# Transformer stack with several token mixers, MLPs and per-layer embeddings

A Trainium2 kernel in raw Bass, and a series of changes to it. Each change is traced through the code, then its result is given.

The kernel runs a list of stages over 256 tokens of width 1024, keeping the residual `X` in SBUF, with each engine's instruction stream written out separately. Weights stream in as units of 2048 columns through a three-slot `raw` buffer; ScalarE makes the `w_hi` part, VectorE the `w_lo` part, and PE forms most products with a unit from three matmuls over a six-slot ring. In a projection, PE fills `bank(0)` and `bank(1)` for the two token tiles, ScalarE evacuates the first and VectorE the second, and their increments of `proj_free[0]` and `proj_free[1]` let PE write the banks again. GpSimd computes reciprocal root-mean-squares, applies causal masks and loads some rows. All cross-engine order comes from semaphores, most of whose expected counts `Signal.due` tracks per engine, with `Turn` adding the part that depends on a hardware loop's index.

## The inputs

The reference program's inputs, by name, type and shape:

~~~text
x: float32 [1, 256, 1024]
p: float32 [2, 1, 256, 256]
norm_ffn1: float32 [2, 1024]
w_ffn1_gu: float32 [2, 1024, 5632]
w_ffn1_down: float32 [2, 2816, 1024]
norm_mix: float32 [2, 1024]
w_qkv: float32 [1, 1024, 3072]
q_norm: float32 [1, 64]
k_norm: float32 [1, 64]
w_o: float32 [1, 1024, 1024]
w_pool_in: float32 [1, 1024, 1024]
w_pool_grp: float32 [1, 4, 256, 256]
pool_scale: float32 [1, 1024]
norm_ffn2: float32 [2, 1024]
w_ffn2_gu: float32 [2, 1024, 5632]
w_ffn2_down: float32 [2, 2816, 1024]
norm_ple: float32 [2, 1024]
w_ple_gate: float32 [2, 1024, 1024]
w_ple_proj: float32 [2, 256, 1024]
norm_g_2: float32 [2, 4, 1024]
mlp_w_up_2: float32 [2, 1024, 4096]
mlp_w_down_2: float32 [2, 4096, 1024]
nsa_w_in_2: float32 [1, 1024, 2608]
nsa_cmp_pos_2: float32 [1, 2, 32, 64]
nsa_cmp_w1_2: float32 [1, 2, 2048, 256]
nsa_cmp_w2_2: float32 [1, 2, 256, 64]
nsa_w_out_2: float32 [1, 1024, 1024]
fox_w_in_2: float32 [1, 1024, 3088]
fox_b_f_2: float32 [1, 16]
fox_w_out_2: float32 [1, 1024, 1024]
swa_w_in_2: float32 [0, 1024, 1280]
swa_b_in_2: float32 [0, 1280]
swa_sinks_2: float32 [0, 16]
swa_w_out_2: float32 [0, 1024, 1024]
swa_b_out_2: float32 [0, 1024]
~~~

## The kernel

This version passes the check below. Parts that the changes do not touch are left out, as marked.

~~~python
from contextlib import ExitStack
import numpy as np
import concourse.bass as bass
from concourse import mybir
P = 128
TOKENS, DM = 256, 1024
TT = TOKENS // P
KC = DM // P
HEADS, DH = 16, 64
PAIRS = HEADS // 2
SLOT_HEAD = (0, 2, 1, 3)
GROUPS = 4
HG = HEADS // GROUPS
PLE = 256
D_FF, D_MLP = 2816, 4096
FFN_BLOCKS = D_FF // 256
MLP_BLOCKS = D_MLP // 512
WINDOWS = (2, 4, 8, 16)
CMP_LEN, CMP_STRIDE = 32, 16
NCMP = (TOKENS - CMP_LEN) // CMP_STRIDE + 1
CPAD = 32
CMP_HID = 256
EPS = 1e-6
QSCALE = DH ** -0.5
NEG = -1e30
UNIT = 2048
RAW, RING = 3, 6
FFN_U = 3 * FFN_BLOCKS
MLP_U = 4 * MLP_BLOCKS
STAGES = [
# ... lines 31 to 34 left out
PAD_UNITS = RAW
CONST = {}
# ... lines 37 to 42 left out
NCONST = _at
COLS = {}
_at = 0
for _name, _n in [("gains", 12 * KC), ("q_gain", 1), ("k_gain", 1), ("cmp_pos", 2 * CMP_LEN // 2),
                  ("cmp_w2", 2 * 2 * DH), ("b_f", HEADS)]:
    COLS[_name] = (_at, _n)
    _at += _n
NCOLS = _at
QKV = 0
QT, KT = 6144, 8192
ACT_AT = 10240
NARENA = 11264
class Signal:
    def __init__(self, nc, ctx, name, free=0):
        self.sem = ctx.enter_context(nc.semaphore(name))
        self.free = free
        self.seen = {}
    def due(self, who, step=1, turn=None):
        v = self.seen.get(who, 0 if who == "pe" else self.free) + step
        self.seen[who] = v
        if turn is not None:
            v = v + turn.i * turn.each[self]
        return self.sem, v
class Turn:
    def __init__(self, i, each, units):
        self.i, self.each, self.units = i, each, units
def network_kernel(nc, stream, x_in, consts_in, cols_in, p_in, rows_in, count_in, out):
    f32, f32r = mybir.dt.float32, mybir.dt.float32r
    ALU, ACT, AX = mybir.AluOpType, mybir.ActivationFunctionType, mybir.AxisListType
    stages = STAGES
    starts, units_total = [], 0
    for _, n in stages:
        starts.append(units_total)
        units_total += n
    units_total += PAD_UNITS
    ctx = ExitStack()
    with ctx:
        def sb(name, cols, dt=f32):
            return ctx.enter_context(nc.sbuf_tensor(name, [P, cols], dt))
        raw = sb("raw", RAW * UNIT)
        w_hi, w_lo = sb("w_hi", RING * UNIT, f32r), sb("w_lo", RING * UNIT, f32r)
        X = sb("X", TT * DM)
# ... lines 85 to 91 left out
        ps = ctx.enter_context(nc.psum_tensor("ps", [P, 8 * 512], f32))
        def bank(b, a=0, n=512):
            return ps[:, b * 512 + a:b * 512 + a + n]
        def at(off, n):
            return arena[:, off:off + n]
# ... lines 97 to 99 left out
        def C(name, a=0, n=None):
            o, m = COLS[name]
            return cols[:, o + a:o + a + (m - a if n is None else n)]
        def xs(tok, a=0, n=DM):
            return X[:, tok * DM + a:tok * DM + a + n]
        def f(ap):
            return ap.bitcast(f32)
        def chunk(t, c, n=1):
            return t[:, c * TOKENS:(c + n) * TOKENS]
        def lhs(t, c, tok):
            return t[:, c * TOKENS + tok * P:c * TOKENS + (tok + 1) * P]
# ... lines 111 to 121 left out
        coefs = stat[:, 288:312]
        def S(name, free=0):
            return Signal(nc, ctx, name, free)
        const_in, x_in_done, row_in, out_done = S("const_in"), S("x_in_done"), S("row_in"), S("out_done")
# ... lines 126 to 148 left out
        split = {"act": 0, "dve": 0}
        def all_of(who, sigs, n):
            for s in sigs:
                s.due(who, n)
# ... lines 153 to 170 left out
        def _(pe):
            me = "pe"
            def unit_ready(u, t=None):
                pe.wait_ge(lo_done.sem, u + 1 + (t.i * t.units if t else 0))
            def three(dst, a_hi, a_lo, b_hi, b_lo, start, stop):
                nc.tensor.matmul(dst, a_hi, b_hi, start=start, stop=False, skip_group_check=True)
                nc.tensor.matmul(dst, a_hi, b_lo, start=False, stop=False, skip_group_check=True)
                return nc.tensor.matmul(dst, a_lo, b_hi, start=False, stop=stop, skip_group_check=True)
            def half_block(dst, tok, us, width, fresh, t, first):
                per = UNIT // width if len(us) == 2 else KC
                per = min(per, KC // len(us))
                for k in range(KC):
                    u = us[k // per]
                    if first and k % per == 0:
                        unit_ready(u, t)
                    if fresh and k % 2 == 0:
                        pe.wait_ge(*hT_ready.due(me))
                    a = (k % per) * width
                    yield k, three(dst, lhs(hT_hi, k, tok), lhs(hT_lo, k, tok), unit_cols(w_hi, u, a, width),
                                   unit_cols(w_lo, u, a, width), k == 0, k == KC - 1)
            def columns(us, free, full, width=512, fresh=False, t=None, between=None):
                for tok in range(TT):
                    if free is not None:
                        pe.wait_ge(*free[tok].due(me, turn=t))
                    for k, mm in half_block(bank(tok, 0, width), tok, us, width, fresh and tok == 0, t, tok == 0):
                        if tok == 0 and k == KC - 1:
                            mm.then_inc(full.sem, 1)
                        if tok == 1 and k % (KC // len(us)) == KC // len(us) - 1:
                            mm.then_inc(unit_used.sem, 1)
                    if tok == 0 and between:
                        between()
            def quarters(u, fresh, b0=4):
                for tok in range(TT):
                    for half in range(2):
                        us = [u + 2 * half, u + 2 * half + 1]
                        go = half_block(bank(b0 + 2 * tok + half), tok, us, 512, fresh and tok + half == 0, None, tok == 0)
                        for k, mm in go:
                            if k == KC - 1 and (tok, half) != (1, 1):
                                mm.then_inc(quarter_full.sem, 1)
                            elif tok == 1 and (k in (3, 7) or (half, k) == (1, 0)):
                                mm.then_inc(unit_used.sem, 1)
            def norm_transpose():
# ... lines 213 to 218 left out
            def mlp(u0, blocks, hc, turns, per_turn):
                step = 2 + hc // 2
                banks_t = hc // 2
                def hidden_transpose(t=None):
                    pe.wait_ge(*hid_ready.due(me, turn=t))
                    for tok in range(TT):
                        for c in range(hc):
# ... lines 226 to 229 left out
                def down(us, first, last, t=None):
                    for u in us:
                        unit_ready(u, t)
                    for _ in range(banks_t):
                        pe.wait_ge(*hidT_ready.due(me, turn=t))
                    for tok in range(TT):
                        for half in range(2):
# ... lines 237 to 246 left out
                def one(j, u, t=None):
                    if j:
                        pe.wait_ge(*hid_ready.due(me, turn=t))
                    columns([u, u + 1], None, gu_full, fresh=j == 0, t=t,
                            between=(lambda: hidden_transpose(t)) if j else None)
# ... lines 252 to 270 left out
            def qkv(u0):
                each = {proj_free[0]: 3, proj_free[1]: 3}
                for _ in range(4):
                    pe.wait_ge(*hT_ready.due(me))
                with pe.Fori(0, 2) as i:
                    t = Turn(i, each, 6)
                    for b in range(3):
                        columns([u0 + 2 * b, u0 + 2 * b + 1], proj_free, proj_full, t=t)
                for s, n in each.items():
                    s.due(me, n)
# ... lines 281 to 294 left out
            def A(b0, h, a, n):
                return ps[:, b0 * 512 + h * 256 + a:b0 * 512 + h * 256 + a + n]
            def stick(u0):
                qkv(u0)
                for sec in range(2):
                    for tok in range(TT):
                        if sec == 0:
                            pe.wait_ge(*qn_ready.due(me))
                        for p in range(PAIRS):
                            mm = nc.tensor.transpose(bank(4 * sec + p // 2, (p % 2) * TOKENS + tok * P, P),
                                                     at(QKV + sec * 2048 + tok * DM + p * P, P), ident)
                            if tok == 1 and p % 2 == 1:
                                mm.then_inc(qk_full.sem, 1)
                for _ in range(4):
                    pe.wait_ge(*tr_act.due(me))
                    pe.wait_ge(*tr_dve.due(me))
                def scores(g):
                    if g:
                        pe.wait_ge(*z_used.due(me))
                    for s in range(HG):
                        h = HG * g + SLOT_HEAD[s]
                        nc.tensor.matmul(A(0, s, 0, 256), head(KT, h, 0, P), head(QT, h), start=True, stop=True)
                        if s == 2:
                            pe.wait_ge(*even_done.due(me))
                        mm = nc.tensor.matmul(bank(2, s * P, P), head(KT, h, P, P), head(QT, h, P, P), start=True, stop=True)
                        if s == 1:
                            mm.then_inc(even_done.sem, 1)
                    mm.then_inc(z_full.sem, 1)
                def weigh(g):
                    pe.wait_ge(*nst_ready.due(me))
                    nA, nB = at(3072, 1024), at(ACT_AT, 512)
                    for b in range(2):
                        nc.tensor.matmul(bank(3 + b), K("after_neg"), nA[:, b * 512:(b + 1) * 512], start=True, stop=False, skip_group_check=True)
                        for s in (2 * b, 2 * b + 1):
                            nc.tensor.matmul(A(3, s, P, P), K("ones_neg"), nB[:, s * P:(s + 1) * P], start=False, stop=True, skip_group_check=True)
                    nc.tensor.matmul(bank(5), K("after_neg"), nB, start=True, stop=True).then_inc(after_full.sem, 1)
                    pe.wait_ge(*w_ready.due(me))
                    wA, wB = at(1536, 1024), at(2560, 512)
                    o = 6 + g % 2
                    for s in range(HG):
                        j = SLOT_HEAD[s]
                        h = HG * g + j
                        r, p = DH * (h % 2), (j // 2) * TOKENS
                        v0, v1 = at(QKV + 4096 + h * DH, DH), at(QKV + 4096 + DM + h * DH, DH)
                        nc.tensor.matmul(ps[r:r + DH, o * 512 + p:o * 512 + p + 256], v0, wA[:, s * 256:(s + 1) * 256], start=True, stop=False, skip_group_check=True)
                        mm = nc.tensor.matmul(ps[r:r + DH, o * 512 + p + P:o * 512 + p + 256], v1, wB[:, s * P:(s + 1) * P], start=False, stop=True, skip_group_check=True)
                    mm.then_inc(hT_full.sem, 1)
                for n in range(GROUPS + 1):
                    if n < GROUPS:
                        scores(n)
                    if n:
                        weigh(n - 1)
                quarters(u0 + 12, True)
# ... lines 348 to 405 left out
            def fox(u0):
# ... lines 407 to 426 left out
                for sec in range(2):
                    for tok in range(TT):
                        if sec == 0:
                            pe.wait_ge(*proj_free[tok].due("pe_all", 21))
                        for p in range(PAIRS):
                            mm = nc.tensor.transpose(bank(4 * sec + p // 2, (p % 2) * TOKENS + tok * P, P),
# ... lines 433 to 445 left out
            def nsa(u0):
                for _ in range(4):
                    pe.wait_ge(*hT_ready.due(me))
                for b in range(5):
                    columns([u0 + 2 * b, u0 + 2 * b + 1], proj_free, proj_full)
# ... lines 451 to 487 left out
                def hidc(kv, fc, a, n):
                    return at(5216 + (kv * 2 + fc) * 128 + a, n)
                for half in range(2):
                    for fc in range(2):
                        nc.tensor.matmul(ps[DH * half:DH * half + DH, 0:128], C("cmp_w2", fc * DH, DH), hidc(0, fc, 0, 128),
                                         start=fc == 0, stop=fc == 1, skip_group_check=True)
                for g in range(GROUPS):
                    for r in range(HG):
                        for fc in range(2):
                            mm = nc.tensor.matmul(ps[CPAD * r:CPAD * r + CPAD, 512 + g * DH:512 + (g + 1) * DH], hidc(1, fc, g * CPAD, CPAD),
                                                  C("cmp_w2", 128 + fc * DH, DH), start=fc == 0, stop=fc == 1, skip_group_check=True)
                mm.then_inc(cmp_full.sem, 1)
                pe.wait_ge(*cmp_kv.due(me))
                for _ in range(4):
                    pe.wait_ge(*tr_dve.due(me))
                    pe.wait_ge(*tr_act.due(me))
                split_before = hT_ready.seen[me]
                def cmp_scores(g, br):
                    if br != "slc":
                        return
                    for s in range(HG):
                        h = HG * g + SLOT_HEAD[s]
                        r = DH * (h % 2)
                        if s == 2:
                            pe.wait_ge(*even_done.due(me))
                        for qt in range(TT):
                            mm = nc.tensor.matmul(bank(7, (qt * HG + SLOT_HEAD[s]) * CPAD, CPAD), head(QT, h, qt * P, P),
                                                  arena[r:r + DH, 5728 + g * CPAD:5728 + (g + 1) * CPAD], start=True, stop=True, skip_group_check=True)
                        if s == 1:
                            mm.then_inc(even_done.sem, 1)
                    mm.then_inc(cs_full.sem, 1)
                def cmp_sums(g, br):
                    if br != "slc":
                        return
                    pe.wait_ge(*cp_exp.due(me))
                    if g:
                        pe.wait_ge(hT_ready.sem, split_before + g)
                    for qt in range(TT):
                        mm = nc.tensor.transpose(bank(7, 256 + qt * P, P), at(5856 + qt * P, P), ident)
# ... lines 527 to 538 left out
                quarters(u0 + 15, True)
            def pool(u0):
                columns([u0, u0 + 1], proj_free, proj_full, fresh=True)
                columns([u0 + 2, u0 + 3], proj_free, proj_full)
# ... lines 543 to 558 left out
                for tok in range(TT):
                    for g in range(4):
                        if tok == 0:
                            pe.wait_ge(*hT_ready.due(me))
                        for c in range(2):
                            a = (g * 2 + c) * 256
# ... lines 565 to 570 left out
            def ple(u0):
# ... lines 572 to 580 left out
                for _ in range(4):
                    pe.wait_ge(*hT_ready.due(me))
                quarters(u0 + 1, False, b0=0)
            pe.wait_ge(const_in.sem, 32)
# ... lines 585 to 593 left out
        def _(act):
            me = "act"
            def split_to(n, t=None):
                n = min(n, units_total)
                while split[me] < n:
                    u = split[me]
                    split[me] += 1
                    more = t.i * t.units if t else 0
                    act.wait_ge(raw_in[u % RAW].sem, 16 * (u // RAW + 1) + (t.i * (16 * t.units // RAW) if t else 0))
                    if u >= RING:
                        act.wait_ge(unit_used.sem, u - RING + 1 + more)
                    r = u % RAW
                    nc.scalar.activation(unit_cols(w_hi, u, 0, UNIT), raw[:, r * UNIT:(r + 1) * UNIT], ACT.Copy).then_inc(hi_done.sem, 1)
            def step(ins):
                ins.then_inc(act_step.sem, 1)
                act.wait_ge(*act_step.due(me))
            def square_x(s):
                for tok in range(TT):
                    if s > 0:
                        act.wait_ge(*x_ready.due(me))
                    nc.scalar.activation(at(4096 + tok * DM, DM), xs(tok), ACT.Square, accum_out=ss[:, tok:tok + 1]).then_inc(ss_ready.sem, 1)
# ... lines 615 to 668 left out
            def qkv(u0):
                each = {proj_full: 3}
                with act.Fori(0, 2) as i:
                    t = Turn(i, each, 6)
                    for b in range(3):
                        evacuate(arena[:, bass.ds(i * 512 + (QKV + b * 2048), 512)], bank(0), t)
                        split_to(u0 + 5 + 2 * (b + 1), t)
                split[me] += 6
                proj_full.due(me, 3)
# ... lines 678 to 680 left out
            def stick(u0):
                qkv(u0)
                split_to(u0 + 16)
                sec = at(QKV, 4096).rearrange("p (s t d) -> p s t d", s=2, t=TT)
                for tok in range(TT):
                    act.wait_ge(*proj_free[tok].due(me, 6))
                    dst = at(6144 + tok * 2048, 2048).rearrange("p (s d) -> p s d", s=2)
                    nc.scalar.activation(dst, sec[:, :, tok, :], ACT.Square).then_inc(sq_ready.sem, 1)
                nc.scalar.preload_act_table_set("natural_log_exp_and_others")
                for b in range(4):
                    act.wait_ge(*qk_full.due(me))
                    nc.scalar.activation(at(QT + b * 512, 512), bank(b), ACT.Copy, scale=q_gain8).then_inc(tr_act.sem, 1)
                qk_full.due(me, 4)
                for n in range(GROUPS + 1):
                    if n < GROUPS:
                        act.wait_ge(*z_full.due(me))
                        if n:
                            act.wait_ge(*z_used.due(me))
                        L = at(0, 1536)
                        step(nc.scalar.activation(L, ps[:, 0:1536], ACT.Abs))
                        step(nc.scalar.activation(L, L, ACT.Exp, scale=-1.0))
                        nc.scalar.activation(L, L, ACT.Ln, bias=1.0).then_inc(l_ready.sem, 1)
                    if n:
                        act.wait_ge(*warg_ready.due(me))
                        nc.scalar.activation(at(1536, 1536), at(1536, 1536), ACT.Exp).then_inc(w_raw.sem, 1)
                        transposed_high(n - 1)
                z_used.due(me)
# ... lines 708 to 716 left out
            def softmax_attention(jobs):
                for n in range(len(jobs) + 1):
# ... lines 719 to 724 left out
                    if n:
                        g, br = jobs[n - 1]
                        act.wait_ge(*t_full.due(me))
                        nc.scalar.activation(at(3072, 1024), ps[:, 3 * 512:5 * 512], ACT.Copy).then_inc(tA_done.sem, 1)
                        if br != "slc":
                            act.wait_ge(*hT_full.due(me))
                            nc.scalar.activation(chunk(hT_hi, 2 * g, 2), bank(7), ACT.Copy).then_inc(hT_hi_done.sem, 1)
            def fox(u0):
                nc.scalar.preload_act_table_set("natural_log_exp_and_others")
                act.wait_ge(*proj_full.due(me))
                nc.scalar.activation(fl[:, 0:HEADS], bank(0, 0, HEADS), ACT.Copy).then_inc(proj_free[0].sem, 1)
                split_to(u0 + 6)
                act.wait_ge(*fl_soft.due(me))
# ... lines 738 to 743 left out
                for b in range(4):
                    act.wait_ge(*qk_full.due(me))
                    nc.scalar.activation(at(QT + b * 512, 512), bank(b), ACT.Copy, scale=QSCALE).then_inc(tr_act.sem, 1)
                qk_full.due(me, 4)
                softmax_attention([(g, "fox") for g in range(GROUPS)])
            def nsa(u0):
# ... lines 750 to 758 left out
                split_to(u0 + 17)
                act.wait_ge(*proj_free[0].due(me, 6))
                act.wait_ge(*proj_free[1].due(me, 6))
                nc.scalar.activation(at(5120, 96), at(5120, 96), ACT.Sigmoid).then_inc(gates_ready.sem, 1)
                for b in range(2):
                    act.wait_ge(*qk_full.due(me))
                    nc.scalar.activation(at(QT + b * 512, 512), bank(b), ACT.Copy, scale=QSCALE).then_inc(tr_act.sem, 1)
                qk_full.due(me, 2)
                for b in range(2):
                    act.wait_ge(*qk_full.due(me))
                    nc.scalar.activation(at(KT + b * 512, 512), bank(4 + b), ACT.Copy).then_inc(tr_act.sem, 1)
                qk_full.due(me, 2)
                for b in range(2):
                    act.wait_ge(*qk_full.due(me))
                    src, dst = bank(b).rearrange("p (g t) -> p g t", g=2), at(b * 512, 512).rearrange("p (g t) -> p g t", g=2)
                    nc.scalar.activation(dst[0:DH], src[0:DH], ACT.Copy)
                    nc.scalar.activation(dst[DH:P, :, 0:TOKENS - 1], src[DH:P, :, 1:TOKENS], ACT.Copy).then_inc(tr_act.sem, 1)
                qk_full.due(me, 2)
                act.wait_ge(*win_tmp.due(me))
                nc.scalar.activation(hT_hi[:, 0:1920], at(2048, 1920), ACT.Copy).then_inc(win_hi.sem, 1)
                nc.scalar.preload_act_table(ACT.Silu)
                act.wait_ge(*zeros_ready.due(me))
# ... lines 781 to 789 left out
                softmax_attention([(g, br) for g in range(GROUPS) for br in ("slc", "win")])
            def pool(u0):
                for b in range(2):
                    evacuate(at(b * 512, 512), bank(0))
                    split_to(u0 + 5 + 2 * (b + 1))
                act.wait_ge(*proj_free[0].due(me, 2))
                act.wait_ge(unit_used.sem, u0 + 4)
                nc.scalar.activation(hT_hi[:, 0:DM], at(0, DM), ACT.Copy).then_inc(u_hi_done.sem, 1)
                act.wait_ge(*proj_free[1].due(me, 2))
                nc.scalar.activation(hT_hi[:, DM:2 * DM], at(DM, DM), ACT.Copy).then_inc(u_hi_done.sem, 1)
                act.wait_ge(unit_used.sem, u0 + 5)
                for b in range(4):
                    act.wait_ge(*pooled.due(me))
                    nc.scalar.activation(chunk(hT_hi, 2 * b, 2), at(2048 + b * 512, 512), ACT.Copy).then_inc(hT_hi_done.sem, 1)
            def ple(u0):
                nc.scalar.preload_act_table(ACT.Sigmoid)
                for q in range(4):
                    if q < 3:
                        act.wait_ge(*quarter_full.due(me))
                    else:
                        act.wait_ge(unit_used.sem, u0 + 5)
                    nc.scalar.activation(at(q * 512, 512), bank(q), ACT.Sigmoid).then_inc(sg_ready.sem, 1)
            act.wait_ge(const_in.sem, 32)
            act.wait_ge(x_in_done.sem, 16)
            nc.scalar.activation(q_gain8, C("q_gain"), ACT.Copy, scale=QSCALE).then_inc(proj_free[0].sem, 1)
            norms = 0
            for s, ((kind, n), u0) in enumerate(zip(stages, starts)):
                square_x(s)
                if kind == "ple":
                    act.wait_ge(*row_in.due(me, 16))
                    nc.scalar.activation(chunk(hid_hi, 0, 2), at(9216, 512), ACT.Copy).then_inc(p_hi_done.sem, 1)
                if kind == "ffn":
                    nc.scalar.preload_act_table(ACT.Silu)
                split_to(u0 + 5)
                h_high(norms)
                norms += 1
                if kind == "ffn":
                    mlp(u0, FFN_BLOCKS, 2, 4, 2, False)
                    quarter_full.due(me, 3)
                elif kind == "mlp":
                    mlp(u0, MLP_BLOCKS, 4, 2, 3, True)
                    row_in.due(me, 16)
                    square_acc(u0 + n)
# ... lines 833 to 843 left out
        def _(dve):
            me = "dve"
            def split_to(n, t=None):
                n = min(n, units_total)
                while split[me] < n:
                    u = split[me]
                    split[me] += 1
                    dve.wait_ge(hi_done.sem, u + 1 + (t.i * t.units if t else 0))
                    r = u % RAW
                    nc.vector.tensor_tensor(unit_cols(w_lo, u, 0, UNIT), raw[:, r * UNIT:(r + 1) * UNIT], f(unit_cols(w_hi, u, 0, UNIT)),
                                            ALU.subtract).then_inc(lo_done.sem, 1)
            def step(ins):
                ins.then_inc(dve_step.sem, 1)
                dve.wait_ge(*dve_step.due(me))
            def normalise():
                for tok in range(TT):
                    dve.wait_ge(*rstd_ready.due(me))
                    nc.vector.tensor_scalar(at(tok * DM, DM), xs(tok), rstd[:, tok:tok + 1], None, ALU.mult).then_inc(xn_ready.sem, 1)
            def h_low(n):
                for b in range(4):
                    dve.wait_ge(*hT_hi_done.due(me))
                    for c in (2 * b, 2 * b + 1):
                        ins = nc.vector.scalar_tensor_tensor(chunk(hT_lo, c), bank(b, (c % 2) * TOKENS, TOKENS), C("gains", n * KC + c, 1),
                                                             f(chunk(hT_hi, c)), ALU.mult, ALU.subtract)
                    ins.then_inc(hT_ready.sem, 1)
            def mlp(u0, blocks, hc, turns, per_turn, relu):
                step_u = 2 + hc // 2
                def combine(tok, t):
                    dve.wait_ge(*silu_done.due(me, turn=t))
                    dst = at(ACT_AT + tok * 512, 512 if relu else 256)
                    a = sil[:, tok * 512:tok * 512 + (512 if relu else 256)]
                    nc.vector.tensor_tensor(dst, a, a if relu else bank(tok, 256, 256), ALU.mult).then_inc(hid_ready.sem, 1)
                def hidden_low(t=None):
                    for b in range(hc // 2):
                        dve.wait_ge(*hidT_hi.due(me, turn=t))
                        nc.vector.tensor_tensor(chunk(hid_lo, 2 * b, 2), bank(2 + b), f(chunk(hid_hi, 2 * b, 2)), ALU.subtract).then_inc(hidT_ready.sem, 1)
                def one(j, u, ahead, t=None):
# ... lines 881 to 929 left out
                            else:
                                step(nc.vector.tensor_tensor(at(q * 512, 512), a, at(row + half * 512, 512), ALU.mult))
                                ins = nc.vector.tensor_tensor(xq, xq, at(q * 512, 512), ALU.add)
                        if half == 1:
                            ins.then_inc(x_ready.sem, 1)
                if kind == "ple":
                    quarter_full.due(me, 3)
            def evacuate(dst, src, done, t=None):
                dve.wait_ge(unit_used.sem, done + (t.i * t.units if t else 0))
                nc.vector.tensor_copy(dst, src).then_inc(proj_free[1].sem, 1)
            def qkv(u0):
                with dve.Fori(0, 2) as i:
                    t = Turn(i, {}, 6)
                    for b in range(3):
                        evacuate(arena[:, bass.ds(i * 512 + (QKV + b * 2048 + DM), 512)], bank(1), u0 + 2 * b + 2, t)
                        split_to(u0 + 5 + 2 * (b + 1), t)
                split[me] += 6
            def stick(u0):
                qkv(u0)
                split_to(u0 + 16)
                secs = at(QKV, 4096).rearrange("p (s t d) -> p s t d", s=2, t=TT)
                for tok in range(TT):
                    dve.wait_ge(*sq_ready.due(me))
                    nc.vector.tensor_reduce(ssq, at(6144 + tok * 2048, 2048).rearrange("p (h d) -> p h d", d=DH), AX.X, ALU.add).then_inc(ssq_ready.sem, 1)
                    dve.wait_ge(*rstdq_ready.due(me))
                    v = secs[:, :, tok, :].rearrange("p s (h d) -> p s h d", d=DH)
                    r = rstdq.rearrange("p (s h) -> p s h", s=2)
                    for s in range(2):
                        ins = nc.vector.tensor_tensor(v[:, s], v[:, s], r[:, s].unsqueeze(2).broadcast_to((P, HEADS, DH)), ALU.mult)
                    ins.then_inc(qn_ready.sem, 1)
                qk_full.due(me, 4)
                for b in range(4):
                    dve.wait_ge(*qk_full.due(me))
                    nc.vector.tensor_scalar(at(KT + b * 512, 512), bank(4 + b), C("k_gain"), None, ALU.mult).then_inc(tr_dve.sem, 1)
                for n in range(GROUPS + 1):
                    if n:
                        dve.wait_ge(*after_full.due(me))
                        dve.wait_ge(*z_used.due(me))
                        ls = at(1536, 1536)
                        nc.vector.tensor_tensor(ls, ls, ps[:, 3 * 512:6 * 512], ALU.add).then_inc(warg_ready.sem, 1)
                    if n < GROUPS:
                        dve.wait_ge(*l_ready.due(me))
                        nc.vector.scalar_tensor_tensor(at(3072, 1024), ps[:, 0:1024], 0.0, at(0, 1024), ALU.max, ALU.add)
                        nc.vector.scalar_tensor_tensor(at(ACT_AT, 512), ps[:, 1024:1536], 0.0, at(1024, 512), ALU.max, ALU.add).then_inc(nst_raw.sem, 1)
                    if n:
                        dve.wait_ge(*hT_hi_done.due(me))
                        b = 6 + (n - 1) % 2
                        nc.vector.tensor_tensor(chunk(hT_lo, 2 * (n - 1), 2), bank(b), f(chunk(hT_hi, 2 * (n - 1), 2)), ALU.subtract).then_inc(hT_ready.sem, 1)
                    if n < GROUPS:
                        nc.vector.scalar_tensor_tensor(at(1536, 1536), ps[:, 0:1536], 0.0, at(0, 1536), ALU.min, ALU.subtract).then_inc(z_used.sem, 1)
# ... lines 980 to 1000 left out
            def group_low(g):
                dve.wait_ge(*hT_hi_done.due(me))
                nc.vector.tensor_tensor(chunk(hT_lo, 2 * g, 2), bank(7), f(chunk(hT_hi, 2 * g, 2)), ALU.subtract).then_inc(hT_ready.sem, 1)
            rows = TT * HG
            def by_row(ap):
                return ap.rearrange("p (a d) -> p a d", a=rows)
            def per_row(c, d=DH):
                return c.unsqueeze(2).broadcast_to((P, rows, d))
            O = by_row(at(ACT_AT + 512, 512))
            def fox(u0):
                evacuate(fl[:, HEADS:2 * HEADS], bank(1, 0, HEADS), u0 + 1)
                dve.wait_ge(*proj_free[0].due(me))
                dve.wait_ge(*proj_free[1].due(me))
                fl3 = fl.rearrange("p (t h) -> p t h", t=TT)
                nc.vector.tensor_tensor(fl3, fl3, C("b_f").unsqueeze(1).broadcast_to((P, TT, HEADS)), ALU.add).then_inc(fl_soft.sem, 1)
# ... lines 1016 to 1021 left out
                nc.vector.tensor_copy(cq, bank(2, 0, 2 * HEADS))
                nc.vector.tensor_scalar(sil[0:HEADS, 0:TOKENS], ps[0:HEADS, 3 * 512:3 * 512 + TOKENS], -1.0, None, ALU.mult).then_inc(c_ready.sem, 1)
                qk_full.due(me, 4)
                for b in range(4):
                    dve.wait_ge(*qk_full.due(me))
                    nc.vector.tensor_copy(at(KT + b * 512, 512), bank(4 + b)).then_inc(tr_dve.sem, 1)
                for n in range(GROUPS + 1):
                    if n < GROUPS:
                        masked_scores(n, n)
                    if n:
# ... lines 1032 to 1034 left out
                        step(nc.vector.reciprocal(rinv[:, m0:m0 + 8], rsum[:, m0:m0 + 8]))
                        nc.vector.tensor_tensor(O, by_row(bank(6)), per_row(rinv[:, m0:m0 + 8]), ALU.mult).then_inc(sums_used.sem, 1)
                        group_low(g)
            def rotate(x, tok, heads, turn, last):
                x1, x2 = x[:, :, 0:32], x[:, :, 32:64]
                c = K("cos", tok * 32, 32).unsqueeze(1).broadcast_to((P, heads, 32))
# ... lines 1041 to 1050 left out
            def nsa(u0):
# ... lines 1052 to 1114 left out
                for n in range(len(jobs) + 1):
# ... lines 1116 to 1128 left out
                    if n:
                        g, x = jobs[n - 1]
                        if x == 1:
                            dve.wait_ge(*cpT_full.due(me))
                            nc.vector.tensor_copy(sil[:, 256:512], bank(7, 256, 256))
                            nc.vector.tensor_tensor(sil[:, 768:1024].rearrange("p (h d) -> p h d", h=HG),
                                                    sil[:, 512 + g * DH:512 + (g + 1) * DH].unsqueeze(1).broadcast_to((P, HG, DH)),
                                                    K("head_block").unsqueeze(2).broadcast_to((P, HG, DH)), ALU.mult).then_inc(cpT_ready.sem, 1)
                            step(nc.vector.tensor_reduce(csum, by_row(scores), AX.X, ALU.add))
                            coef = coefficients(csum, g, 0)
                            c3 = coef.rearrange("p (t h) -> p t h", t=TT)
                            step(nc.vector.tensor_tensor(c3, c3, K("cmp_valid").unsqueeze(2).broadcast_to((P, TT, HG)), ALU.mult))
                            dve.wait_ge(*cpv_full.due(me))
                            nc.vector.tensor_tensor(O, by_row(bank(6)), per_row(coef), ALU.mult).then_inc(sums_used.sem, 1)
                        weights_down()
                        m0 = ((n - 1) % 2) * 8
# ... lines 1145 to 1149 left out
                        if x == 2:
                            group_low(g)
            def pool(u0):
                for b in range(2):
                    evacuate(at(DM + b * 512, 512), bank(1), u0 + 2 * b + 2)
                    split_to(u0 + 5 + 2 * (b + 1))
                for tok in range(TT):
                    dve.wait_ge(*u_hi_done.due(me))
                    nc.vector.tensor_tensor(hT_lo[:, tok * DM:(tok + 1) * DM], at(tok * DM, DM), f(hT_hi[:, tok * DM:(tok + 1) * DM]),
                                            ALU.subtract).then_inc(u_ready.sem, 1)
                dve.wait_ge(*row_in.due(me, 32))
                for b in range(4):
                    if b < 3:
                        dve.wait_ge(*pool_full.due(me))
                    else:
                        dve.wait_ge(unit_used.sem, u0 + 5)
                    inv = at(7168 + b * TOKENS, TOKENS).unsqueeze(1).broadcast_to((P, 2, TOKENS))
                    nc.vector.tensor_tensor(at(2048 + b * 512, 512).rearrange("p (c t) -> p c t", c=2),
                                            bank(b).rearrange("p (c t) -> p c t", c=2), inv, ALU.mult).then_inc(pooled.sem, 1)
                for b in range(4):
                    dve.wait_ge(*hT_hi_done.due(me))
                    nc.vector.tensor_tensor(chunk(hT_lo, 2 * b, 2), at(2048 + b * 512, 512), f(chunk(hT_hi, 2 * b, 2)), ALU.subtract).then_inc(hT_ready.sem, 1)
            nc.vector.memset(nhalf, -0.5).then_inc(proj_free[1].sem, 1)
            dve.wait_ge(const_in.sem, 32)
            dve.wait_ge(x_in_done.sem, 16)
            norms = 0
            for (kind, n), u0 in zip(stages, starts):
                if kind == "ple":
                    dve.wait_ge(*p_hi_done.due(me))
                    row_in.due(me, 16)
                    nc.vector.tensor_tensor(chunk(hid_lo, 0, 2), at(9216, 512), f(chunk(hid_hi, 0, 2)), ALU.subtract).then_inc(p_ready.sem, 1)
                normalise()
                split_to(u0 + 5)
                h_low(norms)
                norms += 1
                if kind == "ffn":
                    mlp(u0, FFN_BLOCKS, 2, 4, 2, False)
                elif kind == "mlp":
                    mlp(u0, MLP_BLOCKS, 4, 2, 3, True)
                elif kind != "ple":
                    {"stick": stick, "pool": pool, "nsa": nsa, "fox": fox}[kind](u0)
                add_to_x(kind, u0 + n, ACT_AT if kind in ("nsa", "fox") else 6144)
        @block.gpsimd
        def _(pool):
            me = "pool"
            def step(ins):
                ins.then_inc(pool_step.sem, 1)
                pool.wait_ge(*pool_step.due(me))
            def inverse_rms(sums, tmp, dst, n, width):
                step(nc.gpsimd.tensor_scalar(tmp, sums, 1.0 / width, EPS, ALU.mult, ALU.add))
                return nc.gpsimd.tensor_tensor(dst, tmp, nhalf[:, 0:n], ALU.pow)
            def rows_rms(first):
                for tok in range(TT):
                    c = first + tok
                    pool.wait_ge(*ss_ready.due(me))
                    inverse_rms(ss[:, c:c + 1], var[:, c:c + 1], rstd[:, c:c + 1], 1, DM).then_inc(rstd_ready.sem, 1)
            def causal_zero(z, heads):
                return nc.gpsimd.affine_select(out=z, in_=z, compare_op=ALU.is_gt, fill=0.0, base=0,
                                               pattern=[[0, heads], [1, P]], channel_multiplier=-1)
            def diagonal_zero(a, b):
                causal_zero(a.rearrange("p (h q) -> p h q", h=HG)[:, :, 0:P], HG)
                return causal_zero(b.rearrange("p (h q) -> p h q", h=HG), HG)
            pool.wait_ge(proj_free[1].sem, 1)
            layer, row = 0, 0
            for (kind, _), nxt in zip(stages, stages[1:] + [("", 0)]):
                rows_rms(0)
                if kind == "stick":
                    for tok in range(TT):
                        pool.wait_ge(*ssq_ready.due(me))
                        inverse_rms(ssq, varq, rstdq, 2 * HEADS, DH).then_inc(rstdq_ready.sem, 1)
                    for n in range(GROUPS + 1):
                        if n < GROUPS:
                            pool.wait_ge(*nst_raw.due(me))
                            diagonal_zero(at(3072, 1024), at(ACT_AT, 512)).then_inc(nst_ready.sem, 1)
                        if n:
                            pool.wait_ge(*w_raw.due(me))
                            diagonal_zero(at(1536, 1024), at(2560, 512)).then_inc(w_ready.sem, 1)
                    hT_ready.due(me, 8)
                elif kind == "pool":
                    pool.wait_ge(*hT_ready.due(me, 4))
                    pool.dma_start(at(6144, DM), rows_in[row]).then_inc(row_in.sem, 16)
                    pool.dma_start(at(7168, 4 * TOKENS), count_in).then_inc(row_in.sem, 16)
                    row += 1
                    hT_ready.due(me, 4)
                elif kind == "ffn":
                    pool.wait_ge(*hT_ready.due(me, 4))
                    if nxt[0] == "ple":
                        pool.dma_start(at(9216, 2 * TOKENS), p_in[layer]).then_inc(row_in.sem, 16)
                        layer += 1
                elif kind == "ple":
                    hT_ready.due(me, 4)
                else:
                    if kind == "nsa":
                        nc.gpsimd.memset(at(5216, 512), 0.0).then_inc(zeros_ready.sem, 1)
                    pool.wait_ge(*hT_ready.due(me, 4 if kind == "mlp" else 8))
                    pool.dma_start(at(6144 if kind == "mlp" else ACT_AT, DM), rows_in[row]).then_inc(row_in.sem, 16)
                    row += 1
                    rows_rms(2)
def chunks(w):
    k, n = w.shape[0] // P, w.shape[1]
    return w.reshape(k, P, n).transpose(1, 0, 2).reshape(P, k * n)
# ... lines 1251 to 1264 left out
def mlp_units(w_up, w_down):
    return interleave([as_units(chunks(w_up[:, 512 * j:512 * (j + 1)])) for j in range(MLP_BLOCKS)],
                      [as_units(chunks(w_down[512 * j:512 * (j + 1)])) for j in range(MLP_BLOCKS)])
def block_units(w, order):
    return [u for b in order for u in as_units(chunks(w[:, 512 * b:512 * (b + 1)]))]
QKV_ORDER = [0, 2, 4, 1, 3, 5]
# ... lines 1271 to 1280 left out
    def put(name, a):
        o, n = CONST[name]
        out[:, o:o + n] = np.asarray(a, np.float32).reshape(P, n)
# ... lines 1284 to 1302 left out
    def put(name, a):
        o, n = COLS[name]
        out[:, o:o + n] = a.reshape(P, n)
# ... lines 1306 to 1314 left out
def kernel(**inputs):
# ... lines 1316 to 1349 left out
    args = [nc.dram_tensor(n, a.shape, mybir.dt.float32, kind="ExternalInput").ap() for n, a in arrays.items()]
    out = nc.dram_tensor("out", (TT, P, DM), mybir.dt.float32, kind="ExternalOutput").ap()
# ... lines 1352 to 1355 left out
~~~

## The check

Each version is built for the chip and then run in the instruction-level simulator with its race detector on. The run must end, and the outputs must be finite and agree with the reference within bounds. A version can fail by a data race (a PSUM bank conflict among them), a semaphore race, a deadlock, NaN or inf, wrong values, a read of memory that it has not written, or a refusal by the build. The simulator fills memory that was never written with NaN and refuses most reads of bytes that still belong to an earlier tile.

## Change 1, to the kernel above

~~~diff
--- before.py
+++ after.py
@@ -58,7 +58,7 @@
         self.free = free
         self.seen = {}
     def due(self, who, step=1, turn=None):
-        v = self.seen.get(who, 0 if who == "pe" else self.free) + step
+        v = self.seen.get(who, -self.free if who == "pe" else 0) + step
         self.seen[who] = v
         if turn is not None:
             v = v + turn.i * turn.each[self]
@@ -191,7 +191,9 @@
             def columns(us, free, full, width=512, fresh=False, t=None, between=None):
                 for tok in range(TT):
                     if free is not None:
-                        pe.wait_ge(*free[tok].due(me, turn=t))
+                        sem, v = free[tok].due(me, turn=t)
+                        if t is not None or v > 0:
+                            pe.wait_ge(sem, v)
                     for k, mm in half_block(bank(tok, 0, width), tok, us, width, fresh and tok == 0, t, tok == 0):
                         if tok == 0 and k == KC - 1:
                             mm.then_inc(full.sem, 1)
@@ -811,7 +813,6 @@
                     nc.scalar.activation(at(q * 512, 512), bank(q), ACT.Sigmoid).then_inc(sg_ready.sem, 1)
             act.wait_ge(const_in.sem, 32)
             act.wait_ge(x_in_done.sem, 16)
-            nc.scalar.activation(q_gain8, C("q_gain"), ACT.Copy, scale=QSCALE).then_inc(proj_free[0].sem, 1)
             norms = 0
             for s, ((kind, n), u0) in enumerate(zip(stages, starts)):
                 square_x(s)
@@ -945,6 +946,7 @@
                         split_to(u0 + 5 + 2 * (b + 1), t)
                 split[me] += 6
             def stick(u0):
+                nc.vector.tensor_scalar(q_gain8, C("q_gain"), QSCALE, None, ALU.mult)
                 qkv(u0)
                 split_to(u0 + 16)
                 secs = at(QKV, 4096).rearrange("p (s t d) -> p s t d", s=2, t=TT)
@@ -1169,7 +1171,6 @@
                 for b in range(4):
                     dve.wait_ge(*hT_hi_done.due(me))
                     nc.vector.tensor_tensor(chunk(hT_lo, 2 * b, 2), at(2048 + b * 512, 512), f(chunk(hT_hi, 2 * b, 2)), ALU.subtract).then_inc(hT_ready.sem, 1)
-            nc.vector.memset(nhalf, -0.5).then_inc(proj_free[1].sem, 1)
             dve.wait_ge(const_in.sem, 32)
             dve.wait_ge(x_in_done.sem, 16)
             norms = 0
@@ -1209,7 +1210,7 @@
             def diagonal_zero(a, b):
                 causal_zero(a.rearrange("p (h q) -> p h q", h=HG)[:, :, 0:P], HG)
                 return causal_zero(b.rearrange("p (h q) -> p h q", h=HG), HG)
-            pool.wait_ge(proj_free[1].sem, 1)
+            step(nc.gpsimd.memset(nhalf, -0.5))
             layer, row = 0, 0
             for (kind, _), nxt in zip(stages, stages[1:] + [("", 0)]):
                 rows_rms(0)
~~~

The initial increments of `proj_free` are removed, `due` starts PE at `-self.free` and the other engines at 0, `columns` now waits only where `t` is given or the count is above 0, `q_gain8` moves to VectorE in `stick`, and `nhalf` to GpSimd. Two things are to be checked: whether every wait on `proj_free`, including the `"pe_all"` one in `fox`, names a count its increments reach, and whether `q_gain8` is complete before ScalarE's `tr_act` activations read it.

Each `proj_free` semaphore had one initial increment, carried by the `q_gain8` activation and the `nhalf` memset; both are deleted. Non-PE counts started at the one that `self.free` stands for and now start at 0, so `"pe_all"` asks for 21 instead of 22 while its supply is also one smaller. PE's count starts at -1: in `qkv` its three calls give 0, 1, 2 plus `t.i * 3`, so block k waits for the k evacuations before it. The guard can drop only a first value of 0, which would hold back nothing.

VectorE issues the `tensor_scalar` into `q_gain8` after `const_in` and ahead of the six `evacuate` copies of `qkv`. The Trainium skill's page "PSUM — Partial Sum Buffer" states that VectorE's queue is strict FIFO. ScalarE's `stick` waits on `proj_free[1]` for six more increments, and its `tr_act` copies come later still, behind `qk_full`. The copy that gives the sixth increment is a later VectorE compute instruction than the write, so by strict FIFO the write is complete once ScalarE has waited for that increment, and the read finds it. GpSimd's `step` waits for its `memset` before `inverse_rms` reads `nhalf`.

Verdict: it passes the check.

Result: the version passed the check.

## Change 2, to the kernel above

~~~diff
--- before.py
+++ after.py
@@ -505,6 +505,8 @@
                 def cmp_scores(g, br):
                     if br != "slc":
                         return
+                    if g >= 2:
+                        pe.wait_ge(hT_ready.sem, split_before + g - 1)
                     for s in range(HG):
                         h = HG * g + SLOT_HEAD[s]
                         r = DH * (h % 2)
~~~

The change makes PE wait in `cmp_scores`, for groups 2 and up, until `hT_ready` reaches `split_before + g - 1` before it writes `bank(7)`. Two things are to be checked: whether VectorE's `group_low` can bring `hT_ready` to that value without needing anything PE issues after the wait, and whether the later `hT_ready` waits in `cmp_sums` and `quarters` keep their right counts.

`group_low` raises `hT_ready` once per group, on VectorE's job with `x == 2`. Counted from `split_before`, `group_low(0)` supplies +1 and `group_low(1)` supplies +2. The new wait asks for +1 at g = 2 and +2 at g = 3, so it needs `group_low(g - 2)`. The jobs run `for g in range(GROUPS) for br in ("slc", "win")`: group g - 2's "win" is job 2g - 3, which the printed loops finish at n = 2g - 2, while `cmp_scores` for g belongs to job 2g. Moreover `cmp_sums` for group g - 1, job 2g - 2, already waits for `split_before + g - 1`, the same value. Nothing that PE issues after the new wait feeds it.

The new line names `hT_ready.sem` with a computed value and does not call `due`, so `seen[me]` is unchanged. `cmp_sums` still asks for `split_before + g`, met by `group_low(g - 1)`. `quarters(u0 + 15, True)` calls `due` at k = 0, 2, 4, 6 of its first block, giving +1 to +4, one per group.

Verdict: it passes the check.

Result: the version passed the check.

## Change 3, on top of change 1

~~~diff
--- before.py
+++ after.py
@@ -946,7 +946,6 @@
                         split_to(u0 + 5 + 2 * (b + 1), t)
                 split[me] += 6
             def stick(u0):
-                nc.vector.tensor_scalar(q_gain8, C("q_gain"), QSCALE, None, ALU.mult)
                 qkv(u0)
                 split_to(u0 + 16)
                 secs = at(QKV, 4096).rearrange("p (s t d) -> p s t d", s=2, t=TT)
~~~

The change deletes from VectorE's `stick` the `tensor_scalar` that multiplies `C("q_gain")` by `QSCALE` into `q_gain8`. Two things are to be checked: whether the `proj_free[1]` increments from `qkv` still match the counts its waiters expect, and whether `q_gain8` holds the scaled gain when ScalarE's `stick` uses it as the `scale` of the `QT` copies.

The deleted `tensor_scalar` carried no `then_inc`. `proj_free[1]` is raised by `evacuate`, three times a turn over two turns in `qkv`, and ScalarE's `proj_free[tok].due(me, 6)` asks for six more. PE's block k in `qkv` still waits for the k evacuations before it. These counts stay matched, so `stick` goes through its projections, squares and transposes; PE's transposes wait for `qn_ready`, which does not involve `q_gain8`.

In the version it starts from, the deleted line is what fills `q_gain8`, because ScalarE's activation that wrote it ahead of the stages is already gone there. `C("q_gain")` is a different buffer, a slice of `cols` that holds the unscaled gain. After `qk_full`, ScalarE issues `nc.scalar.activation(at(QT + b * 512, 512), bank(b), ACT.Copy, scale=q_gain8)`, which takes `q_gain8` as its per-partition scale. At b = 0 that operand's bytes have had no write, so the copy reads unwritten SBUF. On a chip, the queries would be scaled by whatever those bytes held.

Verdict: it reads memory that it has not written, or goes out of bounds.

Result: the version read memory that it had not written, or went out of bounds.

~~~text
RuntimeError: Attempt to read data for sbuf tensor stat (id: 18) accessed memory that's uninitialized
~~~
